# A change to a kernel

A Trainium2 kernel in Tile. Each change is traced through the code before it is run; then its result is given, and at the end why.

## The inputs

From the reference program:

~~~python
D_MODEL = 2048
BATCH = 1
SEQ = 256
DEPTH = 1
HEAD_DIM = 64
N_MIXERS = 4
GROUP_WIDTH = D_MODEL // N_MIXERS
N_HEADS = GROUP_WIDTH // HEAD_DIM
NSA_KV_HEADS = 2
NSA_GQA = N_HEADS // NSA_KV_HEADS
CMP_LEN = 32
CMP_STRIDE = 16
SLC_LEN = 64
SLC_TOP = 16
WINDOW = 512
FORCE_BONUS = 1.0e3
N_BUCKETS = 32
MAX_DISTANCE = 1024
CONV_W = 3
CHUNK = 128
Q_BLOCK = 128
D_FF = -(-8 * D_MODEL // (3 * 256)) * 256
NEG_INF = -1.0e30
A_Q_COLS = N_HEADS * HEAD_DIM
A_KV_COLS = 6 * NSA_KV_HEADS * HEAD_DIM
A_GATE_COLS = 3 * N_HEADS
B_COLS = 3 * GROUP_WIDTH
C_COLS = 2 * GROUP_WIDTH
D_COLS = 3 * GROUP_WIDTH
SPLIT_POINTS = (A_Q_COLS, A_Q_COLS + A_KV_COLS, A_Q_COLS + A_KV_COLS + A_GATE_COLS, A_Q_COLS + A_KV_COLS + A_GATE_COLS + B_COLS, A_Q_COLS + A_KV_COLS + A_GATE_COLS + B_COLS + C_COLS)
W_IN_COLS = SPLIT_POINTS[-1] + D_COLS
CHUNK_2 = 64
D_PLE = 256
EPS = 1e-6
POOL_WIDTH = D_MODEL // 2
POOL_WINDOWS = (2, 4, 8, 16)
POOL_GROUPS = len(POOL_WINDOWS)
def setup_inputs(seed=0):
    out = dict(first_inputs(seed))
    for name, value in second_inputs(seed + 1).items():
        if name != "x":
            out[name + "_2"] = value
    return out
def setup_inputs(seed=0):
    import zlib
    import numpy as np
    out = dict(_drawn_inputs(seed))
    spreads = {}
    factors = {'q_gain': 3.347,
     'k_gain': 3.217,
     'mix_norm_gain_2': 3.833,
     'q_lat_gain_2': 8.0,
     'kv_lat_gain_2': 7.998,
     'q_norm_gain_2': 8.0,
     'k_norm_gain_2': 8.0,
     'ffn_norm_gain_2': 17.016,
     'ple_norm_gain_2': 64.0}
    for name, (base, spread) in spreads.items():
        noise = np.random.default_rng([zlib.crc32(name.encode()), seed]).standard_normal(out[name].shape)
        drawn = base * np.exp(spread * noise) if base else spread * noise
        out[name] = __import__('jax').numpy.asarray(drawn.astype(out[name].dtype))
    for name, factor in factors.items():
        out[name] = (out[name] * factor).astype(out[name].dtype)
    return out
~~~

## The kernel

This version passes the check below. Parts that the changes do not touch are left out, as marked.

~~~python
import numpy as np
import concourse.bass as bass
import concourse.tile as tile
from concourse import mybir
F32 = mybir.dt.float32
F32R = mybir.dt.float32r
BF = mybir.dt.bfloat16
I32 = mybir.dt.int32
U32 = mybir.dt.uint32
AF = mybir.ActivationFunctionType
OP = mybir.AluOpType
AX = mybir.AxisListType
T = 256
D = 2048
DFF = 5632
NEG = -1.0e30
CH = 1024
GORD = [3, 2, 1, 0]
HORD = [0, 4, 1, 5, 2, 6, 3, 7]
def blocks(w):
    k, c = w.shape
    b = w.reshape(k // 128, 128, c // 128, 128).transpose(2, 0, 1, 3).reshape(-1, 8, 128, 128)
    return np.ascontiguousarray(b.transpose(0, 2, 1, 3)).reshape(-1, 128, CH)
def blocks_first(w):
    k = w.shape[0] // 128
    b = w.reshape(k, 128, -1, 128).transpose(0, 2, 1, 3)
    f = np.ascontiguousarray(b[:, :4]).reshape(-1, 8, 128, 128).transpose(0, 2, 1, 3).reshape(-1, 128, CH)
    return np.ascontiguousarray(np.concatenate([f, blocks(w[:, 512:])], axis=0))
def rows(w, n):
    k, c = w.shape
    return np.ascontiguousarray(w.reshape(k // (128 * n), n, 128, c).transpose(0, 2, 1, 3)).reshape(-1, 128, n * c)
def cols(v):
    return v.reshape(-1, 128).T
COLS = {}
CONST = {}
def rel_bucket_np(n):
    import math
    n = np.maximum(n, 0)
    nf = np.maximum(n, 1).astype(np.float32)
    large = 16 + (np.log(nf / np.float32(16)) / np.float32(math.log(64)) * np.float32(16)).astype(np.int32)
    return np.where(n < 16, n, np.minimum(large, 31))
def layout(i):
# ... lines 43 to 87 left out
    a["subk"] = np.ascontiguousarray(np.stack([i["sub_k1_2"][0], i["sub_k2_2"][0]], axis=1).transpose(3, 0, 1, 2)).reshape(128, 2048)
    a["w_u"] = np.ascontiguousarray(i["expert_u_2"][0])
    a["w_vd"] = np.ascontiguousarray(i["expert_v_2"][0][:, :CH])
    a["w_vs"] = np.ascontiguousarray(i["expert_v_2"][0][:, CH:])
# ... lines 92 to 131 left out
    keep = {
        "ident": np.eye(128, dtype=f),
        "iota": np.tile(r.astype(f), (128, 1)),
        "sel2": (r[:, None] // 64 == np.arange(2)[None, :]).astype(f),
        "one": np.ones((128, 1), f),
        "invf": np.tile(inv, 4)[:, None],
    }
    cmask = np.zeros((128, 2, 8, 16), f)
    for tt in range(2):
# ... lines 141 to 150 left out
    for name, p in (("keep", keep), ("mixc", mix), ("rotc", {"rot": rot, "inv16": np.tile(inv16.reshape(1, 64), (128, 1))})):
# ... lines 152 to 160 left out
    a["past"] = np.tile(np.where(dist < 0, f(NEG), f(0.0)).astype(f), (8, 1))
    a["cmaskb"] = np.concatenate([(r < 64).astype(f)[None, :], np.where(r >= 64, f(NEG), f(0.0)).astype(f)[None, :]], axis=1)
    return a
class Lanes:
    def __init__(self, n):
        self.lanes = [[] for _ in range(n)]
    def add(self, lane, gen):
        self.lanes[lane].append(gen)
    def step(self):
        for lane in self.lanes:
            while lane:
                try:
                    next(lane[0])
                    break
                except StopIteration:
                    lane.pop(0)
    def step_one(self, j):
        lane = self.lanes[j]
        while lane:
            try:
                next(lane[0])
                break
            except StopIteration:
                lane.pop(0)
    def finish(self, which=None):
        while any(self.lanes if which is None else [self.lanes[j] for j in which]):
            self.step()
def program(tc, A, out, stage=99, dbg=None):
    nc = tc.nc
    import contextlib
    es = contextlib.ExitStack()
    pool = lambda name, bufs, **k: es.enter_context(tc.tile_pool(name=name, bufs=bufs, **k))
    const = pool("const", 1)
    big = pool("big", 10)
    rawp = pool("rawp", 4)
    hip = pool("hip", 3)
    lop = pool("lop", 3)
    psum = pool("psum", 1, space=bass.MemoryType.PSUM)
    dram = pool("scratch", 1, space=bass.MemoryType.DRAM)
    es.enter_context(tc.manual_schedule())
    V, S, G, PE, SP = nc.vector, nc.scalar, nc.gpsimd, nc.tensor, nc.sync
    def slab(name, dt=F32):
        return big.tile([128, 4096], dt, name=name, tag="big")
    class Part:
        def __init__(self, t, s):
            self.t, self.s = t, s
        def __getitem__(self, at):
            return self.t[at[1] // 8][(at[0], at[1] % 8, slice(self.s * T, self.s * T + T))][(slice(None),) + at[2:]]
        def both(self, k):
            return self.t[k // 8][:, k % 8]
    def halves(name):
        t = [slab(name + h, F32R).rearrange("p (k t) -> p k t", t=2 * T) for h in "hl"]
        return Part(t, 0), Part(t, 1)
    class Carve:
        def __init__(self, name, dt=F32, t=None):
            self.t, self.n = slab(name, dt) if t is None else t, 0
        def __call__(self, *shape, p=128):
            n = int(np.prod(shape))
            assert self.n + n <= 4096, (self.n, shape)
            v = self.t[:p, self.n:self.n + n]
            self.n += n
            if len(shape) > 1:
                names = "abcd"[:len(shape)]
                v = v.rearrange("p (%s) -> p %s" % (" ".join(names), " ".join(names)),
                                **{k: s for k, s in zip(names, shape)})
            return v
    accT = psum.tile([128, 2048], F32, name="acc")
    bgT = psum.tile([128, 2048], F32, name="bg")
    class Banks:
        def __init__(self, t, first, n):
            self.t, self.first, self.n, self.at = t, first, n, 0
        def next(self):
            j = self.first + self.at % self.n
            self.at += 1
            return self.t[:, j * 512:j * 512 + 512]
    accp, bgA, bgO, bgN = Banks(accT, 0, 4), Banks(bgT, 0, 2), Banks(bgT, 2, 1), Banks(bgT, 3, 1)
    def bank(p, name):
        return p.next()
    order = []
    whole = set()
    def add(name, first=0, last=None, F=CH, split=True):
        ap = A[name]
        for j in range(first, ap.shape[0] if last is None else last):
            if not split:
                whole.add(len(order))
            order.append((ap[j], ap.shape[2]))
    def add_kout(name, nk, half):
        ap = A[name]
        for j in range(nk):
            order.append((ap[j * 128:(j + 1) * 128, half * CH:(half + 1) * CH], CH))
    add("w_aq"); add("w_av"); add("w_av1"); add("w_dqk"); add("w_dv"); add("w_cu"); add("w_cv"); add("w_b")
    add("w_out1"); add("w_out2")
# ... lines 253 to 258 left out
    if stage > 3:
        add("w_pq", split=False)
        whole.update(range(len(order), len(order) + 128))
        add_kout("w_vd", 128, 0)
    if stage > 4:
        add("w_pp"); add("w_pg")
    st = dict(dma=0, split=0, cur=-1, blk=8)
    raw, hi, lo = {}, {}, {}
    def dma_one(part=1):
        j = int(st["dma"])
        if j < len(order):
            src, F = order[j]
            a, b = int(st["dma"] % 1 * F), int((st["dma"] % 1 + part) * F)
            if a == 0:
                raw[j] = rawp.tile([128, CH], F32, name="raw", tag="raw")
            SP.dma_start(raw[j][:, a:b], src[:, a:b])
            st["dma"] += part
    def split_one(part=1):
        j = int(st["split"])
        if j in whole:
            hi[j], lo[j] = raw.pop(j), None
            st["split"] += 1
        elif j < len(order):
            F = order[j][1]
            a, b = int(st["split"] % 1 * F), int((st["split"] % 1 + part) * F)
            if a == 0:
                hi[j] = hip.tile([128, CH], F32R, name="whi", tag="whi")
                lo[j] = lop.tile([128, CH], F32R, name="wlo", tag="wlo")
# ... lines 287 to 293 left out
    flags = {}
    def until(name):
        while not flags.get(name):
            lanes.step()
    def next_chunk():
        if st["cur"] >= 0:
            del hi[st["cur"]], lo[st["cur"]]
            if st["cur"] in whole:
                dma_one()
            lanes.step()
        st["cur"] += 1
        while st["split"] <= st["cur"] + 2 and st["split"] < len(order):
            split_one()
        st["blk"] = 0
        return hi[st["cur"]], lo[st["cur"]]
    def next_block():
        if st["blk"] == 8:
            next_chunk()
        j = st["blk"]
        st["blk"] += 1
        c = st["cur"]
        cut = slice(j * 128, (j + 1) * 128)
        return hi[c][:, cut], None if c in whole else lo[c][:, cut]
    def mm3(ps, wh, wl, xh, xl, start, stop, **k):
        PE.matmul(ps, wh, xh, start=start, stop=False, **k)
        PE.matmul(ps, wh, xl, start=False, stop=False, **k)
        PE.matmul(ps, wl, xh, start=False, stop=stop, **k)
    def project(n, kb, x, done, ready=None, together=0, merge=False):
        xh, xl = x
        pend = []
        if together:
            pend = [(j, bank(accp, "acc")) for j in range(together)]
            for k in range(kb):
                for j, ps in pend:
                    wh, wl = next_block()
                    mm3(ps[:, :T], wh, wl, xh[:, k], xl[:, k], k == 0, k == kb - 1)
            while not ready():
                lanes.step()
            for j, ps in pend:
                done(j, ps[:, :T])
            pend = []
        for j in range(together, n):
            ps = bank(accp, "acc")
            for k in range(kb):
                wh, wl = next_block()
                if merge:
                    PE.matmul(ps, wh, xh.both(k), start=k == 0, stop=False, skip_group_check=True)
                    PE.matmul(ps[:, :T], wl, xh[:, k], start=False, stop=k == kb - 1, skip_group_check=True)
                else:
                    mm3(ps[:, :T], wh, wl, xh[:, k], xl[:, k], k == 0, k == kb - 1)
            pend.append((j, ps))
            while pend and (ready is None or ready() or len(pend) > 3):
                if ready is not None and not ready():
                    while not ready():
                        lanes.step()
                jj, pp = pend.pop(0)
                done(jj, pp if merge else pp[:, :T])
        while pend:
            while ready is not None and not ready():
                lanes.step()
            jj, pp = pend.pop(0)
            done(jj, pp if merge else pp[:, :T])
    def project_t(widths, n_cols, x, done):
        xh, xl = x
        ps = [bank(accp, "acc") for _ in range(2)]
        nk = sum(widths)
        k = 0
# ... lines 361 to 372 left out
        for tt in range(2):
            done(tt, ps[tt][:, :n_cols])
    def project1(n, kb, x, done, ready, beside):
        pend = []
        for j in range(n):
            ps = bank(accp, "acc")
            for k in range(kb):
                w, _ = next_block()
                PE.matmul(ps[:, :T], w, x[:, k], start=k == 0, stop=k == kb - 1)
                if k % 2:
                    beside()
            pend.append((j, ps))
            while len(pend) > 3 and not ready():
                lanes.step()
            while pend and ready():
                jj, pp = pend.pop(0)
                done(jj, pp[:, :T])
    def k_outer(nk, act, evac, first=None):
        parts = dict(first or {})
        seq = [(h, k) for h in range(2) for k in range(nk)]
        for n in range(2):
            if n not in parts:
                parts[n] = act(*seq[n])
        for n, (half, k) in enumerate(seq):
            if k == 0:
                ps = [bank(accp, "acc") for _ in range(4)]
            if n + 2 < len(seq):
                parts[n + 2] = act(*seq[n + 2])
            ah, al = parts.pop(n)
            for j in range(8):
                wh, wl = next_block()
                o = ps[j // 2][:, (j % 2) * T:(j % 2) * T + T]
                PE.matmul(o, wh, ah, start=(k == 0 and j % 2 == 0), stop=False, skip_group_check=True)
                PE.matmul(o, wh, al, start=False, stop=False, skip_group_check=True)
                PE.matmul(o, wl, ah, start=False, stop=(k == nk - 1), skip_group_check=True)
# ... lines 408 to 410 left out
    keep = const.tile([128, nkeep], F32, name="keep")
    colt = const.tile([128, A["cols"].shape[1]], F32, name="colt")
    K = lambda n: keep[:, CONST[n][0]:CONST[n][0] + CONST[n][1]]
    C = lambda n, j=None: colt[:, COLS[n][0]:COLS[n][0] + COLS[n][1]] if j is None else \
        colt[:, COLS[n][0] + j:COLS[n][0] + j + 1]
    ident, iota, sel2, one = K("ident"), K("iota"), K("sel2"), K("one")
    rtok = const.tile([128, 2, 2], F32, name="rtok")
    rb = const.tile([128, T], F32, name="rb")
    sm = const.tile([128, 4, 64], F32, name="sm")
    acc_sq = const.tile([128, T], F32, name="acc_sq")
    sq = const.tile([128, 2, T], F32, name="sq")
    idx = const.tile([128, 2, 128], I32, name="idx")
    def rsqrt(v, y, z):
        G.tensor_scalar(y.bitcast(I32), v.bitcast(I32), -0.5, float(0x5f3759df), op0=OP.mult, op1=OP.add)
        for _ in range(3):
            G.tensor_mul(z, y, y)
            G.tensor_mul(z, z, v)
            G.tensor_scalar(z, z, -0.5, 1.5, op0=OP.mult, op1=OP.add)
            G.tensor_mul(y, y, z)
    def spread(dst, col):
        PE.transpose(dst, col.to_broadcast([128, 128]), ident)
    def x_norm(name, delay=0):
        flags[name] = False
        for _ in range(delay):
            yield
        p = bank(bgN, "pn")
        for tt in range(2):
            PE.matmul(p[:, tt:tt + 1], acc_sq[:, tt * 128:tt * 128 + 128], one, start=True, stop=True)
        v = sm[:, 0, 0:2]
        V.tensor_scalar(v, p[:, 0:2], 1.0 / D, 1e-6, op0=OP.mult, op1=OP.add)
        rsqrt(v, sm[:, 1, 0:2], sm[:, 2, 0:2])
        G.tensor_copy(rtok[:, :, 0], sm[:, 1, 0:2])
        G.tensor_mul(rtok[:, :, 1], sm[:, 1, 0:2], sm[:, 1, 0:2])
        yield
        yield
        p = bank(bgN, "pn")
        for tt in range(2):
            spread(p[:, tt * 128:tt * 128 + 128], rtok[:, tt, 0:1])
        S.copy(rb, p[:, :T])
        flags[name] = True
        yield
    def part(h, l, src, gain):
        if gain is None:
            S.copy(h, src)
            (G if flags.get("gates") else V).tensor_sub(l, src, h.bitcast(F32))
        else:
            S.activation(h, src, AF.Identity, scale=gain)
            V.scalar_tensor_tensor(l, src, gain, h.bitcast(F32), op0=OP.mult, op1=OP.subtract)
    def x_block(j, x, gain, xh, xl, squares=True, e=S):
        part(xh[:, j], xl[:, j], x[:, j], gain[:, j:j + 1])
        if squares:
            x_square(j, x[:, j], e=e)
    def x_square(j, b, acc=acc_sq, e=S):
        s = sq[:, j % 2]
        if e is G:
            G.tensor_mul(s, b, b)
            G.tensor_add(acc, acc, s)
        elif j == 0:
            S.activation(acc, b, AF.Square)
        else:
            S.activation(s, b, AF.Square)
            G.tensor_add(acc, acc, s)
    def residual(gain, xh, xl):
        def done(j, ps):
            V.tensor_add(x[:, j], x[:, j], ps)
            if j:
                x_block(j - 1, x, gain, xh, xl)
        return done
    def view3(t, n=16):
        return t[:, :n * T].rearrange("p (k t) -> p k t", t=T)
    def par(t):
        return view3(t[0]), view3(t[1])
    x = view3(slab("x"))
    xh, xl = halves("x")
    X = (xh, xl)
    x2 = view3(slab("x2"))
    G.memset(sm, 0.0)
    S.activation(sm[:, 3, 0:1], sm[:, 3, 0:1], AF.Square)
    p = bank(bgN, "pn")
    for _ in range(40):
        PE.matmul(p[:, :128], sm[:, 0, 0:1].bitcast(BF)[:, 0:1].to_broadcast([128, 128]), sm[:, 0:1].bitcast(BF)[:, 0, :128],
                  start=True, stop=True)
    SP.dma_start(colt, A["cols"])
    def load(j):
        SP.dma_start(x[:, j:j + 2], A["xt"][:, j:j + 2])
        G.tensor_mul(x2[:, j:j + 2], x[:, j:j + 2], x[:, j:j + 2])
    def first_parts(j):
        for k in range(2):
            x_block(j + k, x, C("norm_mix"), xh, xl, False)
# ... lines 500 to 509 left out
        for _ in range(2 if n == 0 else 1):
            split_one(0.5 if n == 0 else 1)
        load(10 + 2 * n)
    def more_parts():
        for j in range(8, 16, 2):
            first_parts(j - 2)
            V.tensor_add(x2[:, 0:2], x2[:, 0:2], x2[:, j - 6:j - 4])
            yield
        first_parts(14)
        for j in (10, 12, 14):
            V.tensor_add(x2[:, 0:2], x2[:, 0:2], x2[:, j:j + 2])
        V.tensor_add(acc_sq, x2[:, 0], x2[:, 1])
        yield
# ... lines 523 to 529 left out
    M = lambda n: mixc[:, CONST[n][0]:CONST[n][0] + CONST[n][1]]
# ... lines 531 to 535 left out
    wide = cM(2, 128)
# ... lines 537 to 543 left out
    cg, bg, widec, acc_d = cA(2, T), cA(2, T), cA(128), cA(T)
# ... lines 545 to 551 left out
    def bias_gen():
# ... lines 553 to 560 left out
        for _ in range(3):
# ... lines 562 to 565 left out
        scr = dram.tile([8, 512], F32, name="scr")
        G.dma_start(scr, bv)
        G.dma_start(gw, bass.AP(tensor=scr.tensor, offset=scr.offset, ap=[[1, 128], [512, 8], [1, 384]]))
        for _ in range(4):
# ... lines 570 to 575 left out
        for tt in range(2):
# ... lines 577 to 584 left out
    def w1_gen():
        while not flags.get("n1"):
            yield
        G.dma_start(w1.rearrange("p i a e -> p (i a e)"), A["cmp1"])
        G.dma_start(w2.rearrange("p i d -> p (i d)"), A["cmp2"])
        G.tensor_copy(zb[:, :, :, 32:34], C("cpos").rearrange("p (i a h) -> p i a h", i=2, a=8))
        yield
    lanes.add(1, bias_gen())
    lanes.add(3, w1_gen())
    def pairs(fn, dst, tag, acc):
        banks = []
        def po(b):
            if not banks:
                banks.append(bank(bgO, "po"))
            return banks[0][:, b % 2 * T:b % 2 * T + T]
        def lane(j):
            for b in range(4):
                yield from fn(j, b, lambda b=b: po(b))
                n = flags[(tag, b)] = flags.get((tag, b), 0) + 1
                if n == 2:
                    S.copy(dst[:, b], po(b))
                    x_square(b, po(b), acc)
                    flags[(tag, "done", b)] = True
                while b and not flags.get((tag, "done", b - 1)):
                    yield
        return lane
    def group_norm(o, gain, h, l, c, wait=None, name=None, acc=None):
        while wait is not None and not flags.get(wait):
            yield
        if acc is None:
# ... lines 615 to 622 left out
        for tt in range(2):
# ... lines 624 to 630 left out
        for tt in range(2):
# ... lines 632 to 640 left out
        flags[name] = True
        yield
    def a_done(j, ps):
        if j < 4:
            S.activation(sq6[:, j], ps, AF.Square)
            V.tensor_scalar(q[:, j], ps, C("q_gain"), 0.125, op0=OP.mult, op1=OP.mult)
        elif j < 6:
            S.activation(sq6[:, j], ps, AF.Square)
            V.tensor_scalar(ksw[:, j - 4], ps, C("k_gain"), None, op0=OP.mult)
        else:
            V.tensor_mul(kcv[:, j - 6], ps, rb)
    project(8, 16, X, a_done, ready=lambda: flags.get("n1"), together=4)
# ... lines 653 to 656 left out
        for _ in range(3):
# ... lines 658 to 708 left out
        for tt in range(2):
# ... lines 710 to 712 left out
        for tt in range(2):
# ... lines 714 to 718 left out
        for tt in range(2):
# ... lines 720 to 734 left out
    def av_done(tt, ps):
        S.activation(vsw[:, tt], ps[:, :256], AF.Identity, scale=rtok[:, tt, 0:1])
        e = sm[:, 3, tt * 24:tt * 24 + 24]
        V.tensor_scalar(e, ps[:, 256:280], rtok[:, tt, 0:1], None, op0=OP.mult)
        S.activation(e, e, AF.Exp, scale=-1.0)
        V.tensor_scalar(e, e, 1.0, None, op0=OP.add)
        V.reciprocal(gate[:, tt], e)
        flags["av"] = tt == 1
    project_t([3] * 5 + [1], 280, X, av_done)
    def cmp_probs():
# ... lines 745 to 755 left out
        P = pc[:, :, :, :15]
# ... lines 757 to 759 left out
        V.tensor_reduce(m, P, axis=AX.X, op=OP.max)
# ... lines 761 to 763 left out
        V.tensor_reduce(s, P, axis=AX.X, op=OP.add)
# ... lines 765 to 782 left out
        for tt in range(2):
# ... lines 784 to 834 left out
    def d_done(j, ps):
        if j < 4:
            V.scalar_tensor_tensor(dq[:, j], ps, 0.125, rb, op0=OP.mult, op1=OP.mult)
        else:
            V.tensor_mul(dk[:, j - 4], ps, rb)
    project(8, 16, X, d_done)
    def dv_done(tt, ps):
        S.activation(dv[:, tt], ps, AF.Identity, scale=rtok[:, tt, 0:1])
# ... lines 843 to 863 left out
        S.activation(t1, t1, AF.Exp, scale=-1.0)
        yield
        S.activation(t1, t1, AF.Ln, bias=1.0)
# ... lines 867 to 886 left out
    u, vt, oc, wt = cC(4, T), cC(2, 512), cC(4, T), cC(8, 128)
# ... lines 888 to 892 left out
    def u_done(j, ps):
        V.tensor_mul(u[:, j], ps, rb)
        S.activation(u[:, j], u[:, j], AF.Gelu_apprx_tanh)
    project(4, 16, X, u_done)
    def cv_done(tt, ps):
        S.activation(vt[:, tt], ps, AF.Gelu_apprx_tanh, scale=rtok[:, tt, 0:1], accum_out=ln[:, tt:tt + 1])
# ... lines 899 to 902 left out
        for tt in range(2):
# ... lines 904 to 907 left out
        for tt in range(2):
# ... lines 909 to 947 left out
    def o1_done(j, ps):
        V.tensor_add(x[:, j], x[:, j], ps)
# ... lines 950 to 970 left out
        G.dma_start(posi, bass.AP(tensor=A["pos"].tensor, offset=A["pos"].offset, ap=[[0, 128], [1, T]]))
# ... lines 972 to 976 left out
        def parts(v):
            c1 = float(np.float32(np.floor(v * 2.0 ** 11 / 2.0 ** np.ceil(np.log2(v))) / 2.0 ** 11 * 2.0 ** np.ceil(np.log2(v))))
            r1 = v - c1
            c2 = float(np.float32(np.floor(r1 * 2.0 ** 11 / 2.0 ** np.ceil(np.log2(r1))) / 2.0 ** 11 * 2.0 ** np.ceil(np.log2(r1))))
            return c1, c2, float(np.float32(v - c1 - c2))
# ... lines 982 to 1010 left out
    def gu_done(j, ps):
        f, k = divmod(j, 2)
        i = f % 2
        o = (fu if k else fg)[:, i]
        S.copy(o, ps[:, T:])
        V.tensor_add(o, o, ps[:, :T])
        if k == 0:
            V.tensor_mul(fg[:, i], fg[:, i], rb)
            S.activation(fg[:, i], fg[:, i], AF.Silu)
        else:
            V.tensor_mul(fu[:, i], fu[:, i], rb)
            G.tensor_mul(hblk(f), fg[:, i], fu[:, i])
    lanes.add(3, rope_tables())
    ring = slab("ring", F32R).rearrange("p (n s t) -> p n s t", s=2, t=T)
    def act_of(src):
        cnt = [0]
        def act(half, k):
            j = cnt[0] % 8
            cnt[0] += 1
            part(ring[:, j, 0], ring[:, j, 1], src(half, k), None)
            return ring[:, j, 0], ring[:, j, 1]
        return act
    act = act_of(lambda half, k: hblk(k))
    first = {}
    def gu_done2(j, ps):
        gu_done(j, ps)
        if j in (83, 85):
            n = (j - 83) // 2
            first[n] = act(0, n)
    project(88, 16, (xh, xl), gu_done2, ready=lambda: flags.get("n2"), merge=True)
    xh, xl = halves("x")
    def blocks_gen(js, x, gain, xh, xl, e=S):
        for j in js:
            x_block(j, x, gain, xh, xl, e=e)
            if j % 2:
                yield
    def down_evac(half, ps):
        for i, q_ in enumerate(ps):
            j = half * 8 + 2 * i
            V.tensor_add(x[:, j:j + 2], x[:, j:j + 2], q_)
        g = blocks_gen(range(half * 8, half * 8 + 8), x, C("mix2"), xh, xl)
        if half == 0:
            lanes.add(0, g)
        else:
            for _ in g:
                pass
# ... lines 1057 to 1077 left out
    def lat_done(j, ps):
        if j == 8:
            V.tensor_mul(kr, ps, rb)
            return
        V.tensor_mul(lat[:, j], ps, rb)
        if j == 3:
            lanes.add(0, group_norm(lat[:, 0:4], C("kvlat"), lp[:, 1, 0], lp[:, 1, 1], ltmp, None, "kv"))
        if j == 7:
            lanes.add(0, group_norm(lat[:, 4:8], C("qlat"), lp[:, 0, 0], lp[:, 0, 1], ltmp, None, "ql"))
    project(9, 16, (xh, xl), lat_done, ready=lambda: flags.get("n3"))
# ... lines 1088 to 1101 left out
        bufs = [pa, pb]
# ... lines 1103 to 1108 left out
        for _ in range((1, 2, 2, 3)[g]):
# ... lines 1110 to 1122 left out
    def pc_done(base):
        def f(j, ps):
            j += base
            V.tensor_mul(xp[:, j % 4, 16:], ps, rb)
            if j % 2:
                lanes.add(4, window(j // 2))
        return f
    def ss_mm(dst, s, rhs):
        for tt in range(2):
            PE.matmul(dst[:, tt], s[:, tt * 128:tt * 128 + 128], rhs, start=True, stop=True)
    pend_ss = []
    def uq_done(j, ps):
        s = sq2[:, j % 4]
        S.activation(s, ps, AF.Square)
        if j < 8:
            V.tensor_scalar(qn[:, j], ps, C("qn"), float(192 ** -0.5), op0=OP.mult, op1=OP.mult)
        else:
            V.tensor_scalar(qr[:, j - 8], ps, C("qr"), float(192 ** -0.5), op0=OP.mult, op1=OP.mult)
        pend_ss.append((s, 0 if j < 8 else 1, j if j < 8 else j - 8))
        if len(pend_ss) > 2:
            ss_one()
    pss = bank(bgO, "po")
    pssv = pss[:, :48].rearrange("p (k t n) -> p k t n", k=3, t=2)
    def ss_one():
        s, kind, j = pend_ss.pop(0)
        if kind == 1:
            ss_mm(pssv[:, 1, :, 2 * j:2 * j + 2], s, sel2)
        else:
            ss_mm(pssv[:, kind, :, j:j + 1], s, one)
    def rope(t, gained):
        p = bank(bgA, "pa")
        PE.matmul(p[:, :T], rot, t, start=True, stop=True)
        V.tensor_mul(rtmp, p[:, :T], cs_[:, 1])
        G.tensor_mul(t, t, cs_[:, 0])
        G.tensor_add(t, t, rtmp)
    def uk_done(j, ps):
        s = sq2[:, j % 4]
        S.activation(s, ps, AF.Square)
        V.tensor_scalar(kn[:, j], ps, C("kn"), None, op0=OP.mult)
        pend_ss.append((s, 2, j))
        if len(pend_ss) > 2:
            ss_one()
    def kr_gen():
# ... lines 1166 to 1171 left out
        for tt in range(2):
# ... lines 1173 to 1177 left out
    def uv_done(c):
        def f(tt, ps):
            S.copy(vm[:, tt, c * 512:c * 512 + 512], ps)
        return f
# ... lines 1182 to 1196 left out
        for tt in range(2):
# ... lines 1198 to 1208 left out
    def mla(lane, h):
# ... lines 1210 to 1219 left out
        r = slice(64 * j, 64 * j + 64)
        p = bank(bgN, "pn")
        for tt in range(2):
            spread(p[:, tt * 128:tt * 128 + 128], rk_[:, tt, h:h + 1])
        S.copy(rbs, p[:, :T])
        yield
        p = bank(bgA, "pa")
        for tt in range(2):
            ns = 128 * (tt + 1)
# ... lines 1229 to 1235 left out
        for tt in range(2):
# ... lines 1237 to 1240 left out
        for tt in range(2):
            sv = s_[:, tt * 128:tt * 128 + 128 * (tt + 1)]
            S.activation(sv, sv, AF.Exp, scale=rq_[:, tt, h:h + 1], bias=ss[:, 1, tt:tt + 1], accum_out=ss[:, 2, tt:tt + 1])
        yield
        V.reciprocal(ss[:, 3], ss[:, 2])
        for tt in range(2):
            sv = s_[:, tt * 128:tt * 128 + 128 * (tt + 1)]
            V.tensor_scalar(sv, sv, ss[:, 3, tt:tt + 1], None, op0=OP.mult)
        yield
        p = bank(bgA, "pa")
        for k in range(3):
            PE.transpose(p[:, k * 128:k * 128 + 128], s_[:, k * 128:k * 128 + 128], ident)
        S.copy(pt_, p[:, :384].rearrange("p (a t) -> p a t", t=128))
        yield
        while h >= 4 and not flags.get("uv"):
            yield
        o = bank(bgO, "po")
        PE.matmul(o[:, 0:128], vm[:, 0, h * 128:h * 128 + 128], pt_[:, 0], start=True, stop=True)
        for k in range(2):
# ... lines 1260 to 1262 left out
    def mla_lane(lane):
        for _ in range(2 * lane):
            yield
        for h in range(lane, 8, 3):
            yield from mla(lane, h)
        flags[("mla", lane)] = True
# ... lines 1269 to 1275 left out
    def pool_done(j, ps):
        part(m2[:, 0, j], m2[:, 1, j], ps, C("pool_scale", j))
# ... lines 1278 to 1281 left out
    def oo_done(j, ps):
        V.tensor_add(x[:, j], x[:, j], ps)
# ... lines 1284 to 1287 left out
    def x_gained(j):
        S.activation(xg[:, j], x[:, j], AF.Identity, scale=C("ffn2", j))
        x_square(j, x[:, j])
    def last_mix(j, ps):
        V.tensor_add(x[:, j], x[:, j], ps)
        if j:
            x_gained(j - 1)
    project(16, 8, (m3[:, 0], m3[:, 1]), last_mix)
    x_gained(15)
    if stage == 3:
        SP.dma_start(out["x"], x)
        es.close()
        return
    lanes.add(0, x_norm("n4", 3))
    xs = dram.tile([128, 16, T], F32, name="xs")
    SP.dma_start(xs, x)
    cK = Carve("cK")
    subk, qring, eg = cK(8, 2, 128), cK(4, T), cK(2, 3, 128)
    G.dma_start(subk.rearrange("p h s n -> p (h s n)"), A["subk"])
    sc = slab("sc").rearrange("p (t h s n) -> p t h s n", t=2, h=8, s=2)
    cT = Carve("cT")
    cand, oh = cT(2, 16, 16), cT(2, 2, 16, 16)
    vv, ii, iif = cT(2, 2, 16), cT(2, 2, 16).bitcast(U32), cT(2, 2, 16)
    vs, ci, cf, c1, gs = cT(2, 16), cT(2, 16).bitcast(U32), cT(2, 16), cT(2, 2, 16), cT(2, 4)
    xf = cT(2, 16)
    e1T, e2T, wT = sq[:, 0], sq[:, 1], acc_sq
    gate_ = rb.rearrange("p (t s) -> p t s", t=2)
    wv = sm.rearrange("p a b -> p (a b)").rearrange("p (t s) -> p t s", t=2)
    def pq_done(j, ps):
        h, s = divmod(j, 2)
        if len(pend_sc) == 4:
            score()
        qv = qring[:, j % 4]
        V.tensor_mul(qv, ps, rb)
        pend_sc.append((h, s, qv))
    pend_sc = []
    def score():
        h, s, qv = pend_sc.pop(0)
        p = bank(bgA, "pa")
        for tt in range(2):
            PE.matmul(p[:, tt * 128:tt * 128 + 128], qv[:, tt * 128:tt * 128 + 128], subk[:, h, s], start=True, stop=True)
        S.copy(sc[:, :, h, s], p[:, :256].rearrange("p (t n) -> p t n", t=2))
        flags[("sc", h)] = flags.get(("sc", h), 0) + 1
    def scores():
        for _ in range(16):
            while not pend_sc:
                yield
            yield
            score()
        flags["sc"] = True
    lanes.add(3, scores())
    LOW = -3.0e38
# ... lines 1340 to 1354 left out
    def topk():
        for h in range(8):
# ... lines 1357 to 1362 left out
            for tt in range(2):
                G.tensor_add(cand[:, tt], vv[:, tt, 0][:, :, None].to_broadcast([128, 16, 16]),
                             vv[:, tt, 1][:, None, :].to_broadcast([128, 16, 16]))
            yield
            yield from top16([(cand[:, tt].rearrange("p a b -> p (a b)"), vs[:, tt], ci[:, tt]) for tt in range(2)])
# ... lines 1368 to 1374 left out
            for tt in range(2):
                S.activation(eg[:, tt, 2, hs], vs[:, tt], AF.Exp, bias=gs[:, tt, 0:1], accum_out=gs[:, tt, 1:2])
            io = iota[:, 0:16][:, None, :].to_broadcast([128, 16, 16])
            yield
            for tt, s in both:
                V.tensor_tensor(oh[:, tt, s], c1[:, tt, s][:, :, None].to_broadcast([128, 16, 16]), io, op=OP.is_equal)
                G.tensor_mul(oh[:, tt, s], oh[:, tt, s], iif[:, tt, s][:, None, :].to_broadcast([128, 16, 16]))
            yield
            yield
# ... lines 1384 to 1386 left out
            for tt in range(2):
                G.tensor_scalar(xf[:, tt], eg[:, tt, 0, hs], 128.0, None, op0=OP.mult)
                G.tensor_add(xf[:, tt], xf[:, tt], eg[:, tt, 1, hs])
                G.tensor_copy(idx[:, tt, hs], xf[:, tt])
            flags[("idx", h)] = True
            yield
            for tt in range(2):
                g = eg[:, tt, 2, hs]
                G.tensor_scalar(g, g, gs[:, tt, 2:3], None, op0=OP.mult)
        yield
        while not flags.get("pq"):
            yield
        G.tensor_copy(gate_, eg[:, :, 2])
        for tt in range(2):
            p = bank(bgA, "pa")
            for k in range(2):
                PE.transpose(p[:, k * 128:k * 128 + 128], eg[:, tt, k], ident)
# ... lines 1404 to 1407 left out
    rows_ = [slab("rows%d" % j).rearrange("p (n d) -> p n d", n=2) for j in range(5)]
    row = [t[:, j] for t in rows_ for j in range(2)]
    gs_ = {}
    def turn(tt):
        for j in range(16):
            PE.transpose(accT[:, j * 128:j * 128 + 128], xg[:, j, tt * 128:tt * 128 + 128], ident)
    def gather(dst, src, n):
        tt, s = divmod(n, 128)
        G.indirect_dma_start(dst, None, src, bass.IndirectOffsetOnAxis(ap=idx[:, tt, s:s + 1], axis=0))
    def weights(tt):
        w = wv[:, tt]
        S.activation(w, w, AF.Gelu_apprx_tanh, scale=rtok[:, tt, 0:1])
        G.tensor_mul(w, w, gate_[:, tt])
        p = bank(bgN, "pn")
        PE.transpose(p[:, :128], w, ident)
        S.copy(wT[:, tt * 128:tt * 128 + 128], p[:, :128])
        flags[("w", tt)] = True
    def u_rows():
        seat = [n % 10 if n < 128 else n % 4 for n in range(256)]
        m, busy = 0, {}
        for n in range(256):
            tt, s = divmod(n, 128)
            if n == 0:
                while not flags.get("pq"):
                    while m < 256 and seat[m] not in busy and flags.get(("idx", m % 128 // 16)):
                        gather(row[seat[m]], A["w_u"], m)
                        busy[seat[m]] = m
                        m += 1
                    yield
                if not tt:
                    turn(0)
            while True:
                while m < 256 and seat[m] not in busy and flags.get(("idx", m % 128 // 16)):
                    gather(row[seat[m]], A["w_u"], m)
                    busy[seat[m]] = m
                    m += 1
                if n < m:
                    break
                yield
            r = row[seat[n]]
            V.scalar_tensor_tensor(r, r, 1.0, accT, op0=OP.mult, op1=OP.mult, accum_out=wv[:, tt, s:s + 1])
            del busy[seat[n]]
            if s == 127:
                if not tt:
                    turn(1)
                weights(tt)
            yield
        flags["u"] = True
    def spots(tt):
        while not (flags.get("topk") and flags.get(("w", tt))):
            yield
        if not tt:
            for j in range(8):
                gs_[j] = view3(slab("G%d" % j))
            for j in range(2):
                gs_["Q", j] = hip.tile([128, CH], F32, name="Q", tag="whi").rearrange("p (t e) -> p t e", t=8)
                gs_["P", j] = lop.tile([128, CH], F32, name="P", tag="wlo").rearrange("p (t e) -> p t e", t=8)
            ne2 = gs_["n"] = lop.tile([128, CH], F32, name="ne2", tag="wlo")[:, :T]
            G.tensor_scalar(ne2, e2T, -1.0, None, op0=OP.mult)
        wide = [128, 8, 128]
        io = iota[:, None, :].to_broadcast(wide)
        def put(n, p):
            t0 = tt * 128 + n * 8
            pv = p.rearrange("p (t i) -> p i t", t=8)
            for a in range(8):
                S.copy(gs_[a][:, :, t0:t0 + 8], pv[:, 16 * a:16 * a + 16])
        for n in range(16):
            i = n % 2
            Q, P = gs_["Q", i], gs_["P", i]
            t0 = tt * 128 + n * 8
            ts = slice(t0, t0 + 8)
            if tt:
                V.tensor_tensor(Q, io, e2T[:, ts][:, :, None].to_broadcast(wide), op=OP.is_equal)
            else:
                for k in range(8):
                    S.activation(Q[:, k], iota, AF.Abs, bias=gs_["n"][:, t0 + k:t0 + k + 1])
                    S.activation(Q[:, k], Q[:, k], AF.Relu, scale=-1.0, bias=one)
            V.tensor_tensor(P, io, e1T[:, ts][:, :, None].to_broadcast(wide), op=OP.is_equal)
            G.tensor_mul(P, P, wT[:, ts][:, :, None].to_broadcast(wide))
            yield
            p = (accT if tt else bgT)[:, i * 1024:i * 1024 + 1024]
            for k in range(8):
                PE.matmul(p[:, k * 128:k * 128 + 128], Q[:, k], P[:, k], start=True, stop=True)
            for _ in range(1 if tt else 4):
                yield
            put(n, p)
            yield
        flags[("g", tt)] = True
    vrow = [t.rearrange("p n d -> p (n d)").rearrange("p (n d) -> p n d", n=4)[:, j] for t in rows_[:2] for j in range(4)]
    xb = {}
    def v_rows():
        while not flags.get("u"):
            yield
        m, busy = 0, {}
        sacc = bgT[:, 0:1024]
        for n in range(256):
            tt, s = divmod(n, 128)
            while m < 256 and m % 8 not in busy:
                gather(vrow[m % 8], A["w_vs"], m)
                busy[m % 8] = m
                m += 1
            r, w = vrow[n % 8], wv[:, tt, s:s + 1]
            if s == 0:
                V.tensor_scalar(sacc, r, w, None, op0=OP.mult)
            else:
                V.scalar_tensor_tensor(sacc, r, w, sacc, op0=OP.mult, op1=OP.add)
            del busy[n % 8]
            if s == 127:
                if tt:
                    t = vrow[1]
                else:
                    t = gs_["t"] = hip.tile([128, CH], F32, name="tok", tag="whi")
                S.copy(t, sacc)
                p = bgT[:, 1024:2048]
                for j in range(8):
                    PE.transpose(p[:, j * 128:j * 128 + 128], t[:, j * 128:j * 128 + 128], ident)
                while "x" not in xb:
                    yield
                o = xb["x"][:, 8:16, tt * 128:tt * 128 + 128]
                V.tensor_add(o, o, p.rearrange("p (k t) -> p k t", k=8))
            yield
        flags["v"] = True
    lanes.add(2, topk())
    lanes.add(4, u_rows())
    lanes.add(1, spots(0))
    lanes.add(1, spots(1))
    def beside():
        lanes.step_one(2)
        lanes.step_one(4)
    project1(16, 16, xg, pq_done, lambda: flags.get("n4"), beside)
    until("sc")
    flags["pq"] = True
    lanes.add(4, v_rows())
    until("u")
    until(("g", 1))
    ps = [bank(accp, "acc") for _ in range(4)]
    for k in range(128):
        if k == 40:
            xb["x"] = view3(slab("x"))
            SP.dma_start(xb["x"], xs)
        if k == 80:
            xb["h"], xb["l"] = halves("x")
            cE = xb["c"] = Carve("cE")
            pf = cE(2, T)
            G.dma_start(pf, A["pt"])
            pl = xb["p"] = slab("pl", F32R).rearrange("p (s k t) -> p s k t", s=2, t=T)
        if k == 84:
            for j in range(2):
                part(pl[:, 0, j], pl[:, 1, j], pf[:, j], None)
        for j in range(8):
            w, _ = next_block()
            o = ps[j // 2][:, (j % 2) * T:(j % 2) * T + T]
            PE.matmul(o, w, gs_[k // 16][:, k % 16], start=(k == 0 and j % 2 == 0), stop=k == 127, skip_group_check=True)
        if k % 2:
            lanes.step_one(4)
    x, xh, xl = xb["x"], xb["h"], xb["l"]
    for i, q_ in enumerate(ps):
        V.tensor_add(x[:, 2 * i:2 * i + 2], x[:, 2 * i:2 * i + 2], q_.rearrange("p (k t) -> p k t", t=T))
    for j in range(8):
        x_block(j, x, C("ple"), xh, xl)
    until("v")
    for j in range(8, 16):
        x_block(j, x, C("ple"), xh, xl)
    if stage == 4:
        SP.dma_start(out["x"], x)
        es.close()
        return
    lanes.add(0, x_norm("n5", 3))
    gt5 = xb["c"](4, T)
    pl = xb["p"]
    pp = view3(slab("pp"))
    def pp_done(j, ps):
        (V.tensor_copy if j % 2 else S.copy)(pp[:, j], ps)
    project(16, 2, (pl[:, 0], pl[:, 1]), pp_done)
    def g_done(j, ps):
        t = gt5[:, j % 4]
        V.tensor_mul(t, ps, rb)
        S.activation(t, t, AF.Sigmoid)
        V.tensor_mul(t, t, pp[:, j])
        V.tensor_add(t, t, x[:, j])
        SP.dma_start(out["x"][:, j], t)
    project(16, 16, (xh, xl), g_done, ready=lambda: flags.get("n5"))
    lanes.finish()
    es.close()
def kernel(**inputs):
    import concourse.bacc as bacc
    from concourse.bass_utils import run_bass_kernel_spmd
    arrays = layout(inputs)
    nc = bacc.Bacc("TRN2", target_bir_lowering=False, num_devices=1)
    A = {n: nc.dram_tensor(n, a.shape, mybir.dt.from_np(a.dtype), kind="ExternalInput").ap() for n, a in arrays.items()}
    o = nc.dram_tensor("out", (128, 16, T), F32, kind="ExternalOutput").ap()
    with tile.TileContext(nc) as tc:
        program(tc, A, {"x": o})
    r = run_bass_kernel_spmd(nc, [arrays], core_ids=[0])
    y = r.results[0]["out"]
    return np.ascontiguousarray(y.transpose(2, 1, 0)).reshape(1, T, D)
~~~

## The check

Each version is built for the chip and then run in the instruction-level simulator with its race detector on. The run must end, and the outputs must be finite and agree with the reference within bounds. A version can fail by a data race, a semaphore race, a deadlock, NaN or inf, wrong values, a read of memory that it has not written, or a refusal by the build. The simulator fills memory that was never written with NaN and refuses most reads of bytes that still belong to an earlier tile. Tile gives a tile its slot at its first write; tiles of one tag take their slots in the order in which the code first writes them, while other ready work may be reordered; a deadlock over slots is found when the kernel is built.

## Change 1, to the kernel above

~~~diff
--- before.py
+++ after.py
@@ -195,9 +195,18 @@
     rawp = pool("rawp", 4)
     hip = pool("hip", 3)
     lop = pool("lop", 3)
-    psum = pool("psum", 1, space=bass.MemoryType.PSUM)
+    banks_ = []
+    def psum(name, bufs):
+        p = contextlib.ExitStack()
+        t = p.enter_context(tc.tile_pool(name=name, bufs=bufs, space=bass.MemoryType.PSUM))
+        banks_.append(p)
+        return t
+    def psum_close(n):
+        for _ in range(n):
+            banks_.pop().close()
     dram = pool("scratch", 1, space=bass.MemoryType.DRAM)
     es.enter_context(tc.manual_schedule())
+    accp, bgA, bgO, bgN = psum("accp", 4), psum("bgA", 2), psum("bgO", 1), psum("bgN", 1)
     V, S, G, PE, SP = nc.vector, nc.scalar, nc.gpsimd, nc.tensor, nc.sync
     def slab(name, dt=F32):
         return big.tile([128, 4096], dt, name=name, tag="big")
@@ -224,18 +233,8 @@
                 v = v.rearrange("p (%s) -> p %s" % (" ".join(names), " ".join(names)),
                                 **{k: s for k, s in zip(names, shape)})
             return v
-    accT = psum.tile([128, 2048], F32, name="acc")
-    bgT = psum.tile([128, 2048], F32, name="bg")
-    class Banks:
-        def __init__(self, t, first, n):
-            self.t, self.first, self.n, self.at = t, first, n, 0
-        def next(self):
-            j = self.first + self.at % self.n
-            self.at += 1
-            return self.t[:, j * 512:j * 512 + 512]
-    accp, bgA, bgO, bgN = Banks(accT, 0, 4), Banks(bgT, 0, 2), Banks(bgT, 2, 1), Banks(bgT, 3, 1)
     def bank(p, name):
-        return p.next()
+        return p.tile([128, 512], F32, name=name, tag="bank")
     order = []
     whole = set()
     def add(name, first=0, last=None, F=CH, split=True):
@@ -382,7 +381,7 @@
                 if k % 2:
                     beside()
             pend.append((j, ps))
-            while len(pend) > 3 and not ready():
+            while len(pend) > 2 and not ready():
                 lanes.step()
             while pend and ready():
                 jj, pp = pend.pop(0)
@@ -1298,6 +1297,14 @@
         SP.dma_start(out["x"], x)
         es.close()
         return
+    psum_close(4)
+    rowp = psum("rowp", 1)
+    accT = rowp.tile([128, 2048], F32, name="yt", tag="yt")
+    accp, bgA = psum("accq", 3), psum("bgQ", 1)
+    bgN = bgA
+    pairs_ = {}
+    def pair(name):
+        return pairs_[name].tile([128, 1024], F32, name=name, tag="pair")
     lanes.add(0, x_norm("n4", 3))
     xs = dram.tile([128, 16, T], F32, name="xs")
     SP.dma_start(xs, x)
@@ -1418,7 +1425,7 @@
         w = wv[:, tt]
         S.activation(w, w, AF.Gelu_apprx_tanh, scale=rtok[:, tt, 0:1])
         G.tensor_mul(w, w, gate_[:, tt])
-        p = bank(bgN, "pn")
+        p = pair("wt") if tt else bank(bgN, "pn")
         PE.transpose(p[:, :128], w, ident)
         S.copy(wT[:, tt * 128:tt * 128 + 128], p[:, :128])
         flags[("w", tt)] = True
@@ -1428,14 +1435,9 @@
         for n in range(256):
             tt, s = divmod(n, 128)
             if n == 0:
-                while not flags.get("pq"):
-                    while m < 256 and seat[m] not in busy and flags.get(("idx", m % 128 // 16)):
-                        gather(row[seat[m]], A["w_u"], m)
-                        busy[seat[m]] = m
-                        m += 1
+                while not flags.get(("idx", 0)):
                     yield
-                if not tt:
-                    turn(0)
+                turn(0)
             while True:
                 while m < 256 and seat[m] not in busy and flags.get(("idx", m % 128 // 16)):
                     gather(row[seat[m]], A["w_u"], m)
@@ -1448,7 +1450,11 @@
             V.scalar_tensor_tensor(r, r, 1.0, accT, op0=OP.mult, op1=OP.mult, accum_out=wv[:, tt, s:s + 1])
             del busy[seat[n]]
             if s == 127:
-                if not tt:
+                if tt:
+                    psum_close(2)
+                    pairs_.update(sacc=psum("sacc", 1), tok=psum("tok", 1), wt=psum("gap", 2))
+                    pairs_["sp"] = pairs_["wt"]
+                else:
                     turn(1)
                 weights(tt)
             yield
@@ -1457,6 +1463,8 @@
         while not (flags.get("topk") and flags.get(("w", tt))):
             yield
         if not tt:
+            psum_close(2)
+            pairs_["sp"] = psum("spots", 2)
             for j in range(8):
                 gs_[j] = view3(slab("G%d" % j))
             for j in range(2):
@@ -1483,9 +1491,13 @@
                     S.activation(Q[:, k], iota, AF.Abs, bias=gs_["n"][:, t0 + k:t0 + k + 1])
                     S.activation(Q[:, k], Q[:, k], AF.Relu, scale=-1.0, bias=one)
             V.tensor_tensor(P, io, e1T[:, ts][:, :, None].to_broadcast(wide), op=OP.is_equal)
-            G.tensor_mul(P, P, wT[:, ts][:, :, None].to_broadcast(wide))
-            yield
-            p = (accT if tt else bgT)[:, i * 1024:i * 1024 + 1024]
+            if tt:
+                G.tensor_mul(P, P, wT[:, ts][:, :, None].to_broadcast(wide))
+            else:
+                for k in range(8):
+                    S.activation(P[:, k], P[:, k], AF.Identity, scale=wT[:, t0 + k:t0 + k + 1])
+            yield
+            p = pair("sp")
             for k in range(8):
                 PE.matmul(p[:, k * 128:k * 128 + 128], Q[:, k], P[:, k], start=True, stop=True)
             for _ in range(1 if tt else 4):
@@ -1499,7 +1511,7 @@
         while not flags.get("u"):
             yield
         m, busy = 0, {}
-        sacc = bgT[:, 0:1024]
+        sacc = None
         for n in range(256):
             tt, s = divmod(n, 128)
             while m < 256 and m % 8 not in busy:
@@ -1508,6 +1520,7 @@
                 m += 1
             r, w = vrow[n % 8], wv[:, tt, s:s + 1]
             if s == 0:
+                sacc = pair("sacc")
                 V.tensor_scalar(sacc, r, w, None, op0=OP.mult)
             else:
                 V.scalar_tensor_tensor(sacc, r, w, sacc, op0=OP.mult, op1=OP.add)
@@ -1518,7 +1531,7 @@
                 else:
                     t = gs_["t"] = hip.tile([128, CH], F32, name="tok", tag="whi")
                 S.copy(t, sacc)
-                p = bgT[:, 1024:2048]
+                p = pair("tok")
                 for j in range(8):
                     PE.transpose(p[:, j * 128:j * 128 + 128], t[:, j * 128:j * 128 + 128], ident)
                 while "x" not in xb:
@@ -1540,6 +1553,8 @@
     lanes.add(4, v_rows())
     until("u")
     until(("g", 1))
+    psum_close(1)
+    accp = psum("accv", 4)
     ps = [bank(accp, "acc") for _ in range(4)]
     for k in range(128):
         if k == 40:
@@ -1568,6 +1583,8 @@
     until("v")
     for j in range(8, 16):
         x_block(j, x, C("ple"), xh, xl)
+    psum_close(3)
+    accp, bgN = psum("accz", 4), psum("bgz", 1)
     if stage == 4:
         SP.dma_start(out["x"], x)
         es.close()
@@ -1588,6 +1605,7 @@
         SP.dma_start(out["x"][:, j], t)
     project(16, 16, (xh, xl), g_done, ready=lambda: flags.get("n5"))
     lanes.finish()
+    psum_close(len(banks_))
     es.close()
 def kernel(**inputs):
     import concourse.bacc as bacc
~~~

### Trace

1. Hunks in order.
   - PSUM becomes separate pools: `accp` 4, `bgA` 2, `bgO` 1 and `bgN` 1, kept on the stack `banks_`.
   - The two fixed tensors and `Banks` go. `bank` now calls `p.tile([128, 512], F32, name=name, tag="bank")`.
   - `project1` holds at most 2 pending results instead of 3 before it must wait.
   - Before stage 4, all four pools close; `rowp` (one [128, 2048] tile), `accq` 3 and `bgQ` 1 open, and `bgN = bgA`.
   - `weights(1)` takes its tile from `pair("wt")`.
   - `u_rows` starts at `("idx", 0)` instead of `pq`.
   - At n=255 two pools close and `sacc`, `tok` and `gap` open.
   - `spots(0)` closes two pools and opens `spots`. Its P scaling moves to ScalarE for tt=0.
   - `v_rows` takes `sacc` and `tok` tiles.
   - Main code opens `accv`, then `accz` and `bgz`.

2. Bank totals. One bank is 2 KiB, or 512 fp32.
   - Start: 4+2+1+1 = 8.
   - Stage 4: `rowp` 4 + 3 + 1 = 8.
   - After `spots(0)` opens its pool: 4 + two pairs of 2 banks = 8.
   - After n=255: `sacc` 2 + `tok` 2 + `gap` 4 = 8.
   - Main loop: 2 + 2 + `accv` 4 = 8.
   - End: 4 + 1 = 5.

   None exceeds the 8 banks that the Trainium skill gives.

3. Stack order. After stage 4 opens, `banks_` = [rowp, accq, bgQ]. `spots(0)` pops bgQ and accq, giving [rowp, spots]. n=255 pops spots and rowp, giving [sacc, tok, gap]. `psum_close(1)` pops gap; accv makes it [sacc, tok, accv]. `psum_close(3)` empties it. The counts match provided that `spots(0)` opens before n=255; step 8 tests that.

4. Can four accumulator slots deadlock in `project`? `together=4` writes four tiles and reads all four before a fifth. In the plain path the fourth append makes `len(pend) > 3`, which forces a wait and a pop before the next `bank`. In `project1` with three slots, the third append meets `len(pend) > 2`, steps until ready, then pops all. No fourth first write precedes a read.

5. Do the early background pools order differently from `Banks`? `Banks.next` reused banks every 2 or 1 calls, so a late read of a reused region would have returned the newer data in the passing version. With the tile pool the later first write waits for the earlier tile's release. Visible uses such as `rope`, `spread` in `mla`, and `x_norm` read before the next take. `pairs` holds one `bgO` tile through its four blocks, and `pss` is held through the `ss_one` calls. Parts of `mla`, `group_norm`, `kr_gen` and `k_outer` are left out, so a late read there cannot be judged.

6. Does the single bank `bgQ` suffice? `x_norm` reads its first `p` with `V.tensor_scalar` before yielding, and its second with `S.copy` in the same step. `score` does matmuls then `S.copy` with no yield. `weights(0)` does a transpose then `S.copy`. `topk` takes one tile per tt; the lines after the transposes are left out. On the printed lines, no user takes a second tile before reading its first.

7. Starting `u_rows` early raises three aliases.
   - `wv` is a view of `sm`, which `x_norm` uses. `("idx", 0)` needs scores, scores need `pq_done`, and `pq_done` needs `n4`, set after the last `sm` read. Closed by that chain.
   - `gate_` is a view of `rb`, and `weights(0)` multiplies by it. Could `weights(0)` run before `G.tensor_copy(gate_, eg[:, :, 2])`? n=112 needs `("idx", 7)`, which needs both scores of h=7. The last score runs in `scores`, whose next line sets `sc`, so `until("sc")` exits and `pq` is set before `topk` finishes h=7. After idx 7, `topk` needs about two steps to reach the copy; n=127 is at least 15 lane-4 steps after n=112. The copy is written first, and all `rb` reads in `pq_done` precede it.
   - `accT` no longer shares banks with the projection. `rowp` and `accq` are both open, so `turn(0)` can run during `project1`. `xg` is complete, since `x_gained(15)` precedes the stage.

   Seats: `seat[m] not in busy` keeps each row free until its `scalar_tensor_tensor` has been written; each gather precedes its read in code. idx flags still gate m.

8. Could a `spots(0)` tile be live when n=255 closes its pool? `p = pair("sp")` is held across four yields before `put`. Let w0 be set at step t0 in lane 4. `topk` sets its flag shortly after the copies, well before t0 on the printed yields. Lane 1 starts at t0+1. Each n costs 1+4+1 = 6 yields, so 16 trips take 96 steps. `u_rows` processes one row per step: n=128 at t0+1, n=255 at t0+128. The last `put` is about t0+95, a margin of some 30 steps. After `pq` no `beside` steps lane 4 separately; `until("u")` steps all lanes equally. The order in step 3 follows too. `spots(1)` waits for w1, so it uses `gap` under `pairs_["sp"]`.

9. Does closing `accq` and `bgQ` in `spots(0)` strand a user? It requires `topk`, which follows `pq`, which follows the end of `project1` and `until("sc")`. `weights(0)` has run. `weights(1)` uses `wt`, assigned just before its call. `x_norm("n5")` sees `bgN` rebound to `bgz`; nested functions read the rebound names.

10. P scaling for tt=0. Old: P[p,k,i] times wT[p,t0+k]. New: for each k, `scale=wT[:, t0 + k:t0 + k + 1]`, a [128,1] pointer on a [128,128] slice. That is the same product; the Trainium skill allows a per-partition pointer scale, and Identity is in every table set. `wT` for tt=0 was written by `weights(0)` before the flag.

11. `v_rows`. s=0 takes `sacc` and writes all 1024 columns by `tensor_scalar`; `S.copy(t, sacc)` is the last read, so the second tile at n=128 waits only on a copy written earlier. `tok` gets eight transposes covering 1024 columns; its `V.tensor_add` precedes the second take. While v_rows waits for `xb["x"]`, these two pools stay open beneath `accv`. `psum_close(1)` removes `gap` only after `("g", 1)`, when every `put` is written. `psum_close(3)` comes after `until("v")` and the four accumulator adds.

12. Weighing. The riskiest access is the `put` read of a `spots` tile near the n=255 close; 96 steps against 128 closes it. Next is `gate_` over `rb`, closed by `pq` being set before h=7's indices. Residual risk is in left-out late reads against the smaller background pools, especially `topk` with one bank. If any of those fails, a slot deadlock is likeliest. The forecast is that the version passes.

Verdict before the run: it passes the check (chance of passing: 77 in 100).

### Result

The version passed the check.

## Why change 1 passed

A near version deadlocked:

~~~text
DeadlockException: Deadlock detected!
Tile acc_15173 (needed by I-15176, InstMatmult from kernel.py::380) is waiting for a slot of tag 'bank' of pool 'accq' (bufs=2); all of that tag's slots are held by acc_15114, acc_15133.
Tile raw_15184 (needed by I-15185, InstDMACopy from kernel.py::273) is waiting for a slot of tag 'raw' (without tag= or offset=, a tile's tag is its name) of pool 'rawp' (bufs=4); all of that tag's slots are held by raw_15123, raw_15134, raw_15144, raw_15174.
If the tiles on a line above must be live at the same time, raise bufs= for their tag or give some of them another tag.
  line 1616, in kernel: with tile.TileContext(nc) as tc:
~~~

From that version to this one:

~~~diff
--- before.py
+++ after.py
@@ -382,5 +382,5 @@
                     beside()
             pend.append((j, ps))
-            while len(pend) > 3 and not ready():
+            while len(pend) > 2 and not ready():
                 lanes.step()
             while pend and ready():
@@ -1301,5 +1301,6 @@
     rowp = psum("rowp", 1)
     accT = rowp.tile([128, 2048], F32, name="yt", tag="yt")
-    accp, bgA, bgN = psum("accq", 2), psum("bgQ", 1), psum("bgM", 1)
+    accp, bgA = psum("accq", 3), psum("bgQ", 1)
+    bgN = bgA
     pairs_ = {}
     def pair(name):
@@ -1463,5 +1464,5 @@
             yield
         if not tt:
-            psum_close(3)
+            psum_close(2)
             pairs_["sp"] = psum("spots", 2)
             for j in range(8):
~~~

The easiest place to break was `project1`, which takes results from `accq` while `n4` is still unset. `pq_done` reads `rb`, and `x_norm("n4", 3)` writes `rb` only after `spread` on TensorE. A pending result therefore keeps its slot until then.

On the printed lines, `n4` needs six steps of lane 0: three delays, the squares, one more yield, then `S.copy(rb, p[:, :T])`. `beside` steps only lanes 2 and 4. `next_chunk` gives lane 0 two steps per result, so the flag comes during the third result at the earliest.

The near version had `psum("accq", 2)`. The third result's first matmul needed a slot before any `done` had been written. The order comes from the code, and the message fits it: `acc_15173`, needed by `I-15176`, waits for `accq (bufs=2)`, held by `acc_15114` and `acc_15133`. The wait for `raw_15184` is likely a consequence, since the weight chunks are released by matmuls behind the stuck one.

Now `accq` has three slots, and `len(pend) > 2` forces `ready()` and the reads before a fourth. `bgN = bgA` frees the bank: 4+3+1 = 8. With one pool fewer, `psum_close(2)` pops `bgQ` and `accq` and leaves `rowp`. The message names the slots that are held; the code writes the reads that would free them after the matmul that needs one.

On a chip. No chip run of this version is shown, and a pass in the simulator leaves that open.

The trace in hindsight. The forecast was right. Step 4 decided it: the third append meets `len(pend) > 2`, so no fourth tile is written before a read. It did not count when `n4` arrives (six steps of lane 0, two per result), which is why two slots were too few. Step 12 ranked the `put` read as riskiest, though the near run broke at `accq`.

Recounted: 96 yields in `spots(0)` against row 255 at t0+128, and bank sums of 8, 8, 8, 8, 8 and 5.

Steps 5 and 6 left doubts on `topk`, `mla`, `group_norm`, `kr_gen` and `k_outer`, parts of which are left out. The pass settles them for the check.

To carry over. When a fixed PSUM tensor becomes a pool, count how many results the loop writes before the first one's reader is written, including the steps until its `ready` flag, and compare that with `bufs` and the pending limit.
